# A change to a kernel

A Trainium2 kernel in raw Bass. Each change is traced through the code before it is run; then its result is given, and at the end why.

## The inputs

From the reference program:

~~~python
D_MODEL = 1024
BATCH = 1
SEQ = 512
DEPTH = 2
CHUNK = 64
HEAD_DIM = 64
CONV_WIDTH = 4
ROPE_THETA = 10000.0
EPS = 1e-6
N_BRANCH = 4
LRU_WIDTH = D_MODEL
LRU_BLOCKS = D_MODEL // HEAD_DIM
LRU_BLOCK = LRU_WIDTH // LRU_BLOCKS
LRU_C = 8.0
SSD_WIDTH = D_MODEL
SSD_HEAD_DIM = 64
SSD_HEADS = SSD_WIDTH // SSD_HEAD_DIM
SSD_GROUPS = 2
SSD_STATE = 128
SSD_CONV_CH = SSD_WIDTH + 2 * SSD_GROUPS * SSD_STATE
SWA_HEADS = D_MODEL // HEAD_DIM
SWA_KV_HEADS = 4
SWA_WIDTH = SWA_HEADS * HEAD_DIM
SWA_KV_WIDTH = SWA_KV_HEADS * HEAD_DIM
WINDOW = 128
WINDOW_CHUNKS = WINDOW // CHUNK
DIFF_HEADS = D_MODEL // (2 * HEAD_DIM)
DIFF_WIDTH = DIFF_HEADS * 2 * HEAD_DIM
Q_BLOCK = 128
IN_SIZES = (LRU_WIDTH, LRU_WIDTH,
            SSD_WIDTH, SSD_CONV_CH, SSD_HEADS,
            SWA_WIDTH, SWA_KV_WIDTH, SWA_KV_WIDTH, SWA_WIDTH,
            DIFF_WIDTH, DIFF_WIDTH, DIFF_WIDTH, DIFF_WIDTH,
            N_BRANCH * D_MODEL)
D_IN = sum(IN_SIZES)
~~~

The reference program's inputs, by name, type and shape:

~~~text
x: float32 [1, 512, 1024]
pre_norm_g: float32 [2, 1024]
w_in: float32 [2, 1024, 15376]
b_merge: float32 [2, 4096]
lru_conv_w: float32 [2, 4, 1024]
lru_conv_b: float32 [2, 1024]
lru_w_r: float32 [2, 16, 64, 64]
lru_b_r: float32 [2, 1024]
lru_w_i: float32 [2, 16, 64, 64]
lru_b_i: float32 [2, 1024]
lru_lambda: float32 [2, 1024]
ssd_conv_w: float32 [2, 4, 1536]
ssd_conv_b: float32 [2, 1536]
ssd_dt_bias: float32 [2, 16]
ssd_a_log: float32 [2, 16]
ssd_d: float32 [2, 16]
ssd_norm_g: float32 [2, 1024]
swa_sinks: float32 [2, 16]
diff_lq1: float32 [2, 64]
diff_lk1: float32 [2, 64]
diff_lq2: float32 [2, 64]
diff_lk2: float32 [2, 64]
diff_norm_g: float32 [2, 128]
w_branch: float32 [2, 4, 1024, 1024]
w_out: float32 [2, 1024, 1024]
post_norm_g: float32 [2, 1024]
~~~

## The kernel

This version passes the check below. Parts that the changes do not touch are left out, as marked.

~~~python
import math
from contextlib import ExitStack
import numpy as np
import concourse.bass as bass
from concourse import mybir
F32 = mybir.dt.float32
F16 = mybir.dt.float16
BF16 = mybir.dt.bfloat16
ACT = mybir.ActivationFunctionType
ALU = mybir.AluOpType
AX = mybir.AxisListType.X
P = 128
D = 1024
S = 512
L = 2
KT = D // P
ST = S // P
HD = 64
# ... lines 19 to 54 left out
SLOT = {(k, i): p for p, (k, i, _, _) in enumerate(PANELS)}
# ... lines 56 to 66 left out
DIFF0 = SLOT[("qd", 0)] + 5
DIFF_END = {DIFF0 + 4 * h + 5: h for h in range(4)}
# ... lines 69 to 76 left out
ROWS_OUT_AT = SUMS_IN + 5
ROWS_IN_AT = {SUMS_IN + 6: 0, SUMS_IN + 7: 1}
ROWS_IN_AT.update({SSD_SLOT[_q] + 3: _q + 2 for _q in range(6)})
# ... lines 80 to 86 stand in the diff
    "load0": 624, "lru_a2": 8, "lru_beta": 4, "lru_bw": 8, "lru_gates": 8, "lru_par": 1, "lru_v": 8, "lru_vv": 8,
    "lru_w": 8, "lru_ww": 8, "lru_y": 8, "m_acc": 24, "m_hi": 8, "m_lo": 8, "out_sq": 8, "pool_chain": 8,
    "post_in": 16, "pre_ss": 4, "rope_dma": 832, "rope_done": 13, "rope_hi": 26, "rope_lo": 26, "rope_sin": 13,
    "rope_stack": 576, "rows_in": 16, "second_in": 16, "sp_exp": 1, "sp_in": 1, "ssd_T": 8, "ssd_exp": 8, "ssd_g": 8,
    "ssd_mt": 8, "ssd_norm": 2, "ssd_out": 8, "ssd_read": 8, "ssd_ss": 2, "ssd_st": 6, "ssd_fall": 8, "ssd_x": 8,
    "ssd_y": 8, "step_in": 16, "sw_T": 16, "sw_Ta": 16, "sw_e": 16, "sw_m": 16, "sw_n": 16, "sw_o": 16, "sw_s": 16,
    "sw_vE": 3, "sw_y": 16, "tile_done": 160, "wbd_in": 64, "wbd_zero": 1, "x_new": 4, "xn_T": 16, "xn_ready": 4,
    "xt_done": 10, "xt_read": 10, "y_hi": 32, "y_lo": 32, "yb_hi": 8, "yb_lo": 8,
}
ENTERED_BY_PARTS = {"xn_T", "h_hi", "h_lo"}
# ... lines 97 to 104 stand in the diff
        return 8, 9
    if p in SSD_SLOT:
        return 11, 14
# ... lines 108 to 131 left out
K_ID, K_TRI, K_ONES, K_COS, K_SIN = 0, 128, 256, 384, 896
# ... lines 133 to 137 left out
def program(nc, x, w_in, w_branch, w_out, w_r, w_i, cols_a, cols_b, rows, post_g, consts, out):
    ctx = ExitStack()
    with ctx:
# ... lines 141 to 146 left out
        X = sb("X", [P, 11264])
        Y = sb("Y", [P, 8416])
# ... lines 149 to 152 left out
        K = sb("K", [P, K_KEPT])
# ... lines 154 to 161 left out
        PS = ctx.enter_context(nc.psum_tensor("PS", [P, 8, 512], F32))
        ident, tri, ones = (K[:, a:a + P] for a in (K_ID, K_TRI, K_ONES))
# ... lines 164 to 190 left out
        vD = [X[:, 6144 + 1024 * b:7168 + 1024 * b].bitcast(F16).rearrange("p (h c n) -> p h c n", h=2, c=ST) for b in range(2)]
# ... lines 192 to 195 left out
        qC = [Y[:, 3072 + 1024 * b:4096 + 1024 * b].bitcast(F16).rearrange("p (u c t n) -> p t u c n", u=2, c=8, t=2) for b in range(2)]
        qC_chunks = [Y[:, 3072 + 1024 * b:4096 + 1024 * b].bitcast(F16).rearrange("p (u c n) -> p u c n", u=2, c=8) for b in range(2)]
        gC = [Y[:, 5120 + 1024 * b:6144 + 1024 * b].rearrange("p (u s) -> p u s", u=2) for b in range(2)]
        wbd = Y[:, 3072:5120].rearrange("p (t r n) -> p t r n", t=8, r=2)
        dtw = Y[:, 2048:2176].rearrange("p (k n) -> p k n", k=KT)
        dtws = Y[:, 2176:2304].bitcast(F16).rearrange("p (h k n) -> p h k n", h=2, k=KT)
        seg = [Y[:, 3072:4096].rearrange("p (j l) -> p j l", j=8), M[:, 6:8, :].rearrange("p u (j l) -> p (u j) l", j=4)]
        est = Y[:, 4096:5120].rearrange("p (j l) -> p j l", j=8)
        xdt, xw, state, yt = (Y[:, 5120 + 512 * i:5632 + 512 * i].rearrange("p (j n) -> p j n", j=8) for i in range(4))
        gm = Y[:, 7168:7296]
        dtv, dta, cs, ecs, dend, cdec = (Y[:, 7296 + 64 * i:7360 + 64 * i].rearrange("p (c j) -> p c j", c=ST) for i in range(6))
        spw = Y[:, 7680:8400].rearrange("p (i n) -> p i n", n=72)
        ea = Y[:, 8400:8416]
# ... lines 209 to 216 stand in the diff
        pg = Y[:, 0:1024]
        Mseq = M[:, :, :].rearrange("p a b -> p (a b)").rearrange("p (s n) -> p s n", s=ST)
        rowsA, rowsB = X[0:A_N, 8192:8192 + P], X[0:B_N, 8192 + P:8192 + 2 * P]
        wo = X[:, 0:8192].bitcast(F16).rearrange("p (h k n) -> p h k n", h=2, k=KT)
# ... lines 221 to 227 left out
        drin = small[:, 48:52].rearrange("p (e t) -> p e t", e=2)
# ... lines 229 to 241 left out
        names = ["cols_in", "first_in", "step_in", "second_in", "rows_in", "first_turned", "first_cols", "first_hi",
# ... lines 243 to 245 left out
                 "cs_ready", "dec_ready", "lru_par", "conv_first", "lru_gates", "lru_a", "lru_v", "lru_w", "lru_a2",
                 "lru_vv", "lru_ww", "lru_beta", "lru_bw", "lru_y", "y_hi", "y_lo", "conv_tanh", "conv_silu",
# ... lines 248 to 259 stand in the diff
            if p < OUT0:
                return wsp[:, p % NB, h]
# ... lines 262 to 291 left out
        def start_tensor(pe, layer):
            pe.wait_ge(s["cols_in"], at("cols_in", 32, layer))
            pe.transpose(PS[:, 4, 0:A_N], rowsA, ident[0:A_N, 0:A_N])
            pe.transpose(PS[:, 5, 0:B_N], rowsB, ident[0:B_N, 0:B_N]).then_inc(s["first_turned"], 1)
# ... lines 296 to 329 left out
        def turned_lo(dve, layer, last):
            for k in range(KT):
                dve.wait_ge(s["h_hi"], at("h_hi", KT * last + k + 1, layer))
                tokens = late if last else early
                dve.scalar_tensor_tensor(out=hT[:, 1, k, tokens], in0=turned_at(k, last), scalar=colA[:, A_G + k:A_G + k + 1],
                                         in1=hT[:, 0, k, tokens], op0=ALU.mult, op1=ALU.subtract).then_inc(s["h_lo"], 1)
# ... lines 336 to 338 left out
        def _(sp):
# ... lines 340 to 348 left out
            sp.dma_start(Y[:, 0:K_N - K_KEPT], consts[:, K_KEPT:K_N]).then_inc(s["masks_in"], 16)
            sp.dma_start(K[:, K_COS:K_KEPT], consts[:, K_COS:K_KEPT]).then_inc(s["tables_in"], 16)
            def one_layer(layer, nxt):
# ... lines 352 to 363 left out
                def load_rows_of_sums(q):
# ... lines 365 to 369 left out
                        sp.wait_ge(s["lru_y"], at("lru_y", 8, layer))
                    if q >= 2:
# ... lines 372 to 377 stand in the diff
                        sp.wait_ge(s["cs_rows"], at("cs_rows", 1, layer))
                        sp.dma_start(sums[layer], csT).then_inc(s["rows_out"], 16)
                    if p in ROWS_IN_AT:
                        load_rows_of_sums(ROWS_IN_AT[p])
                    if p >= 4 and PANELS[p - 4][0] in ROTATED:
# ... lines 383 to 385 left out
                        for t, (own, other) in enumerate(((slice(0, HD), slice(HD, P)), (slice(HD, P), slice(0, HD)))):
# ... lines 387 to 389 left out
                                moves = ((kD[i % 2][other, t], kD[i % 2][own, t]), (kloD[i % 2][other, t], kloD[i % 2][own, t]))
                            else:
# ... lines 392 to 397 stand in the diff
                            sp.wait_ge(s["rope_done"], at("rope_done", rope_index(p - 2), layer))
                        for a, b in ((0, 32), (32, 0), (64, 96), (96, 64)):
# ... lines 400 to 416 left out
        def _(pe):
            pe.wait_ge(s["consts_in"], 16)
            start_tensor(pe, 0)
            def one_layer(layer, nxt):
                def mm(o, a, b, start, stop):
                    return pe.matmul(o, a, b, start=start, stop=stop, skip_group_check=True)
# ... lines 423 to 499 left out
                def before(p):
# ... lines 501 to 514 left out
                    if SWA0 < p <= SWA0 + 8:
                        for e in range(2):
                            n = 2 * (p - 1 - SWA0) + e
                            pe.wait_ge(s["sw_n"], at("sw_n", n + 1, layer))
                            if n >= 2:
                                pe.wait_ge(s["sw_y"], at("sw_y", n - 1, layer))
# ... lines 521 to 549 left out
                    if DIFF0 <= p < DIFF0 + 16:
                        for e in range(2):
                            n = 2 * (p - DIFF0) + e
                            h2, u, i = n // 8, (n // 4) % 2, n % 4
                            if n % 8 == 0:
                                pe.wait_ge(s["rope_stack"], at("rope_stack", stacked_after(6 + 2 * h2), layer))
# ... lines 556 to 562 stand in the diff
                                o = PS[:, 4 + 2 * e + t, 0:(i + 1) * P]
                                q, keys = qD[h2 % 2][:, t, u, i * P:i * P + P], slice(0, (i + 1) * P)
                                mm(o, q, kD[h2 % 2][:, t, u, keys], True, False)
                                mm(o, q, kloD[h2 % 2][:, t, u, keys], False, False)
                                last = mm(o[:, i * P + HD:i * P + P], maskQ, maskK[:, P + HD:PW], False, True)
                            last.then_inc(s["df_s"], 1)
                def between(p):
# ... lines 570 to 586 left out
                    if p in SSD_SLOT:
# ... lines 588 to 593 left out
                        if c > 0:
                            pe.wait_ge(s["ssd_st"], at("ssd_st", 3 * g + c, layer))
                            last = mm(PS[:, 6, :], CT[:, g, c * P:c * P + P], state.rearrange("p j n -> p (j n)"), True, True)
# ... lines 597 to 609 stand in the diff
                            n = 2 * (p - 1 - SWA0) + e
                            j, i = divmod(n, 4)
                            if n == 0:
                                pe.wait_ge(s["sw_vE"], at("sw_vE", 3, layer))
                            pe.wait_ge(s["sw_Ta"], at("sw_Ta", n + 1, layer))
                            for c in range(2):
                                keys = (vC if c else vE)[:, i, HD * j:HD * j + HD]
                                for t in range(2):
                                    o = PS[HD * t:HD * t + HD, 5 + 2 * e, 0:PW].rearrange("p (u n) -> p u n", u=2)[:, :, HD * c:HD * c + HD]
                                    last = mm(o, keys, sPT[:, e, 2 * c:2 * c + 2, HD * t:HD * t + HD], True, True)
                            last.then_inc(s["sw_o"], 1)
# ... lines 621 to 634 left out
                def middle(p):
                    if p in TURN_OF:
                        i = TURN_OF[p]
                        for u in range(2):
                            n = [8, 0, 2, 4, 6].index(i) * 2 + u
                            pe.wait_ge(s["conv_silu"], at("conv_silu", conv_tiles(SLOT[("conv", i)]) - 8 + 1 + u, layer))
                            if n == 0:
                                pe.wait_ge(s["dec_ready"], at("dec_ready", 1, layer))
# ... lines 643 to 648 left out
                            for q in range(ST):
                                last = pe.transpose(PS[:, 5 + 2 * u, q * P:q * P + P], src[:, q * P:q * P + P], ident)
                            last.then_inc(s["xt_done"], 1)
                    if p in SSD_END:
# ... lines 653 to 655 left out
                        for t in range(4):
                            for c in range(ST):
                                last = pe.transpose(PS[:, 4 + t, c * P:c * P + P], z[g][:, c, t * P:t * P + P], ident)
                            last.then_inc(s["ssd_T"], 1)
                def values(p):
                    if DIFF0 < p <= DIFF0 + 16:
# ... lines 662 to 678 stand in the diff
                        h2 = DIFF_END[p]
                        pe.wait_ge(s["df_n"], at("df_n", h2 + 1, layer))
                        for u in range(2):
                            wait_bank(2 * p + 2 + u)
                            for i in range(4):
                                last = pe.transpose(PS[:, (2 * p + 2 + u) % 4, P * i:P * i + P], dO[:, 4 * u + i, :], ident)
                            last.then_inc(s["df_nT"], 1)
# ... lines 686 to 694 left out
                def turn_last(k):
# ... lines 696 to 698 left out
                    pe.transpose(turned_at(k, 1), Mseq[:, 3, k * P:k * P + P], ident).then_inc(s["xn_T"], 1)
# ... lines 700 to 777 left out
        def _(act):
# ... lines 779 to 800 left out
            def one_layer(layer, nxt):
                def link(ins):
                    chain[0] += 1
                    ins.then_inc(s["act_chain"], 1)
                    act.wait_ge(s["act_chain"], chain[0])
# ... lines 806 to 812 left out
                def copy(o, i, scale=1.0):
                    return act.activation(o, i, ACT.Copy, scale=scale)
                def evacuate(p, u):
# ... lines 816 to 843 left out
                    elif kind in ROTATED:
# ... lines 845 to 849 left out
                        copy(rraw[:, u, :], bank, IWS if kind in ("kc", "kd") else IWS / 8).then_inc(s["act_free"], 1)
                    elif kind == "vd":
                        if i >= 2:
                            act.wait_ge(s["df_o"], at("df_o", 8 * (i - 1), layer))
                        copy(vD[i % 2][:, 0, 2 * u:2 * u + 2, :].rearrange("p c n -> p (c n)"), bank, IWS).then_inc(s["vd_hi"], 1)
                    elif kind == "vc":
                        copy(vC[:, 2 * u:2 * u + 2, :].rearrange("p c n -> p (c n)"), bank, IWS).then_inc(s["act_free"], 1)
                    elif kind == "out":
                        square = 3072 + S * (2 * i + u)
                        act.activation(Y[:, square:square + S], bank, ACT.Square, accum_out=part[:, i, u:u + 1]).then_inc(s["out_sq"], 1)
# ... lines 860 to 872 left out
                def exponentials(p):
                    if DIFF0 <= p < DIFF0 + 16:
                        for e in range(2):
# ... lines 876 to 881 stand in the diff
                            act.activation(dsum[:, e], dsum[:, e], ACT.Copy, scale=1.0 / PV_SCALE).then_inc(s["df_e"], 1)
                def local_turned(p):
                    if SWA0 < p <= SWA0 + 8:
                        for e in range(2):
                            n = 2 * (p - 1 - SWA0) + e
                            act.wait_ge(s["sw_T"], at("sw_T", n + 1, layer))
                            if n >= 2:
                                act.wait_ge(s["sw_o"], at("sw_o", n - 1, layer))
                            copy(sPT[:, e].rearrange("p g n -> p (g n)"), PS[:, 5 + 2 * e, :]).then_inc(s["sw_Ta"], 1)
                def before(p):
                    if p in SCAN_SLOT:
                        for u in range(2):
                            t = 2 * SCAN_SLOT[p] + u
                            act.wait_ge(s["lru_y"], at("lru_y", t + 1, layer))
                            copy(Y_HI[0][:, t, :], hbuf[:, u, :]).then_inc(s["y_hi"], 1)
# ... lines 897 to 926 left out
                def between(p):
# ... lines 928 to 938 left out
                    if p == MIXES_IN:
                        act.wait_ge(s["lam_e"], at("lam_e", 1, layer))
                        act.activation(lsum, lsum, ACT.Exp).then_inc(s["lam_e"], 1)
                    if p == SUMS_IN:
                        act.wait_ge(s["cs_done"], at("cs_done", 1, layer))
                        act.wait_ge(s["cs_ready"], at("cs_ready", 1, layer))
                        act.activation(ecs.rearrange("p c j -> p (c j)"), PS[:, 5, 0:64], ACT.Exp)
# ... lines 946 to 959 stand in the diff
                        for u in range(2):
                            act.wait_ge(s["df_y"], at("df_y", 2 * h2 + u + 1, layer))
                            if h2 == 0 and u == 0:
                                act.wait_ge(s["tile_done"], at("tile_done", 2 * (SLOT[("br", 7)] + 1), layer))
                            copy(Y_HI[1][:, 2 * h2 + u, :], dy[:, u, :]).then_inc(s["y_hi"], 1)
                    if p in TURN_OF:
                        i = TURN_OF[p]
                        for u in range(2):
# ... lines 968 to 970 left out
                            if i == 8:
                                copy(Bseq[:, :, P * u:P * u + P], src).then_inc(s["xt_read"], 1)
                            else:
                                t = (i + u) % 4
                                copy(xs[i // 4][:, :, P * t:P * t + P], src, 0.5).then_inc(s["xt_read"], 1)
                    if p in SSD_END:
                        g = SSD_END[p]
                        for t in range(4):
# ... lines 979 to 984 stand in the diff
                    if DIFF0 < p <= DIFF0 + 16:
                        for e in range(2):
                            n = 2 * (p - 1 - DIFF0) + e
                            act.wait_ge(s["df_o"], at("df_o", n + 1, layer))
                            copy(dO[:, n % 8, :], PS[:, 5 + 2 * e, 0:P], 1.0 / PV_SCALE)
                            if n >= 2:
                                act.wait_ge(s["df_or"], at("df_or", n - 1, layer))
                            act.activation(dsq[:, e], PS[:, 5 + 2 * e, 0:P], ACT.Square, scale=1.0 / PV_SCALE, accum_out=dss[:, (n // 8) % 2, n % 8:n % 8 + 1])\
                                .then_inc(s["df_or"], 1)
                    if p > 0 and PANELS[p - 1][0] in ROTATED:
                        rotated_hi(p)
                def head_root(p):
                    if p + 1 in DIFF_END:
                        h2 = DIFF_END[p + 1]
                        act.wait_ge(s["df_or"], at("df_or", 8 * h2 + 8, layer))
                        act.activation(dss[:, h2 % 2], dss[:, h2 % 2], ACT.Sqrt, scale=1.0 / P, bias=eps).then_inc(s["df_sq"], 1)
                        act.activation(small[:, 100:101], eps, ACT.Exp)
                def rotated_hi(p):
# ... lines 1003 to 1006 left out
                    if kind in ("qd", "kd") and i >= 2:
                        act.wait_ge(s["df_s"], at("df_s", 8 * (i - 1), layer))
# ... lines 1009 to 1011 left out
                    for t in range(2):
                        copy(dst[HD * t:HD * t + HD, t], by_chunks(kind, rcos[HD * t:HD * t + HD])).then_inc(s["rope_hi"], 1)
# ... lines 1014 to 1022 left out
                def after(p):
# ... lines 1024 to 1027 left out
                    if SWA0 < p <= SWA0 + 8:
                        for e in range(2):
                            n = 2 * (p - 1 - SWA0) + e
                            j, i = divmod(n, 4)
                            act.wait_ge(s["sw_y"], at("sw_y", n + 1, layer))
                            if n == 0:
                                act.wait_ge(s["tile_done"], at("tile_done", 2 * (SLOT[("br", 3)] + 1), layer))
                            copy(Y_HI[0][:, 2 * j:2 * j + 2, i * P:i * P + P], sy[:, e]).then_inc(s["y_hi"], 1)
                    if PANELS[p][0] == "br" and PANELS[p][1] >= 12:
                        i = PANELS[p][1] - 12
                        for u in range(2):
# ... lines 1039 to 1041 left out
                            copy(Y_HI[0][:, 2 * i + u, :], M[:, 2 * i + u, :], 1.0 / P).then_inc(s["m_hi"], 1)
                for p in range(NP):
                    decays(p)
                    exponentials(p)
                    local_turned(p)
                    if p > 0:
# ... lines 1048 to 1053 stand in the diff
                        for n in splits_in(p):
                            split_hi(n)
                    value_out(p)
# ... lines 1057 to 1082 left out
        def _(dve):
# ... lines 1084 to 1095 left out
            for k in range(KT):
                dve.wait_ge(s["whole_hi"], k + 1)
                dve.scalar_tensor_tensor(out=hT[:, 1, k, :], in0=whole_at(k), scalar=colA[:, A_G + k:A_G + k + 1],
                                         in1=hT[:, 0, k, :], op0=ALU.mult, op1=ALU.subtract).then_inc(s["whole_lo"], 1)
# ... lines 1100 to 1104 left out
            dve.tensor_copy(masks[:, :], Y[:, 0:3 * P]).then_inc(s["tables_cast"], 1)
            chain = [0]
            def one_layer(layer, nxt):
                def link(ins):
                    chain[0] += 1
                    ins.then_inc(s["dve_chain"], 1)
                    dve.wait_ge(s["dve_chain"], chain[0])
                def stt(o, a, c, b, op0, op1):
                    return dve.scalar_tensor_tensor(out=o, in0=a, scalar=c, in1=b, op0=op0, op1=op1)
                def tt(o, a, b, op):
                    return dve.tensor_tensor(o, a, b, op)
                def split_lo(n):
                    p = LOADS[n]
                    dve.wait_ge(s["hi_done"], at("hi_done", n, layer))
                    stt(split_part(p, 1), stage[:, n % NS], WS, split_part(p, 0), ALU.mult, ALU.subtract).then_inc(s["lo_done"], 1)
                def convolve(u, bank, taps, col, step):
# ... lines 1121 to 1123 left out
                    stt(cbuf[:, u, 3:S], bank[:, 0:S - 3], taps[:, col:col + 1], cbuf[:, u, 3:S], ALU.mult, ALU.add).then_inc(s["dve_free"], 1)
                def evacuate(p, u):
# ... lines 1126 to 1128 left out
                    if kind in ("ga", "z", "gc", "gd"):
# ... lines 1130 to 1135 left out
                        else:
                            if kind == "gc" and i >= 2 and u == 0:
                                dve.wait_ge(s["sw_y"], at("sw_y", 4 * (i - 1), layer))
                            dst, g, b = (gC if kind == "gc" else gD)[i % 2][:, u, :], G[:, u], bank
                        stt(dst, g, 1.0, b, ALU.add, ALU.mult).then_inc(s["dve_free"], 1)
# ... lines 1141 to 1147 left out
                    elif kind == "vd":
                        dve.wait_ge(s["vd_hi"], at("vd_hi", 2 * i + u + 1, layer))
                        hi, lo = (vD[i % 2][:, h, 2 * u:2 * u + 2, :].rearrange("p c n -> p (c n)") for h in range(2))
                        stt(lo, bank, IWS, hi, ALU.mult, ALU.subtract).then_inc(s["dve_free"], 1)
                    elif kind == "br":
# ... lines 1153 to 1161 left out
                        stt(dst, G[:, u], 1.0, bank, ALU.add, ALU.mult).then_inc(s["dve_free"], 1)
# ... lines 1163 to 1188 left out
                def scores_in(p):
# ... lines 1190 to 1201 left out
                    if DIFF0 <= p < DIFF0 + 16:
                        for e in range(2):
                            n = 2 * (p - DIFF0) + e
                            nk = (n % 4 + 1) * P
                            dve.wait_ge(s["df_s"], at("df_s", n + 1, layer))
                            dve.tensor_reduce(dm[:, e], PS[:, 4 + 2 * e:6 + 2 * e, 0:nk], AX, ALU.max, negate=True).then_inc(s["df_m"], 1)
                def decays(p):
                    if p in SSD_SLOT:
# ... lines 1210 to 1213 left out
                        tt(est, est, gm.unsqueeze(1).to_broadcast([P, 8, P]), ALU.mult).then_inc(s["ssd_mt"], 1)
                    if p in SSD_END:
# ... lines 1216 to 1219 left out
                        tt(z[g], z[g], grin.unsqueeze(2).to_broadcast([P, ST, S]), ALU.mult).then_inc(s["ssd_norm"], 1)
                def before(p):
                    if p > 0 and PANELS[p - 1][0] == "ga":
                        j = PANELS[p - 1][1]
                        for u in range(2):
                            t = 2 * j + u
                            dve.wait_ge(s["lru_a2"], at("lru_a2", t + 1, layer))
                            stt(vbuf[:, u, :], rbuf[:, u, :], 1.0, vbuf[:, u, :], ALU.add, ALU.mult).then_inc(s["lru_vv"], 1)
                            dve.wait_ge(s["lru_w"], at("lru_w", t + 1, layer))
                            stt(wbuf[:, u, :], wbuf[:, u, :], 1.0, cbuf[:, u, :], ALU.add, ALU.mult).then_inc(s["lru_ww"], 1)
                        dve.wait_ge(s["lru_ww"], at("lru_ww", 2 * j + 2, layer))
                    if p > 0 and PANELS[p - 1][0] == "conv":
                        i = PANELS[p - 1][1]
                        for u in range(2):
# ... lines 1234 to 1239 left out
                            else:
                                if n >= 6:
                                    dve.wait_ge(s["xt_done"], at("xt_done", n - 3, layer))
                                stt(wbuf[:, u, :], rbuf[:, u, :], 1.0, cbuf[:, u, :], ALU.add, ALU.mult).then_inc(s["conv_silu"], 1)
                    if SWA0 <= p < SWA0 + 8:
                        for e in range(2):
                            n = 2 * (p - SWA0) + e
                            dve.wait_ge(s["sw_e"], at("sw_e", n + 1, layer))
                            link(tt(srin[:, e], ssum[:, e], sd[:, e], ALU.add))
                            link(dve.reciprocal(srin[:, e], srin[:, e]))
                            tt(sE[:, e], sE[:, e], srin[:, e].unsqueeze(2).to_broadcast([P, 4, P]), ALU.mult)\
                                .then_inc(s["sw_n"], 1)
                    if DIFF0 <= p < DIFF0 + 16:
                        for e in range(2):
                            n = 2 * (p - DIFF0) + e
                            nk = (n % 4 + 1) * P
# ... lines 1256 to 1265 stand in the diff
                            n = 2 * (p - 1 - SWA0) + e
                            j, i = divmod(n, 4)
                            dve.wait_ge(s["sw_o"], at("sw_o", n + 1, layer))
# ... lines 1269 to 1272 left out
                            stt(sy[:, e], PS[:, 5 + 2 * e, 0:PW].rearrange("p (u n) -> p u n", u=2), 1.0 / P,
                                gC[j % 2][:, :, i * P:i * P + P], ALU.mult, ALU.mult).then_inc(s["sw_y"], 1)
                def scans(p):
                    if p in SCAN_SLOT:
                        for u in range(2):
# ... lines 1278 to 1282 left out
                            stt(hbuf[:, u, :], hbuf[:, u, :], 1.0 / 256, gbuf[:, u, :], ALU.mult, ALU.mult).then_inc(s["lru_y"], 1)
                def between(p):
                    if p == 0:
# ... lines 1286 to 1293 left out
                        stt(dta, dtv, -1.0, ea.unsqueeze(1).to_broadcast([P, ST, 16]), ALU.mult, ALU.mult).then_inc(s["dta_ready"], 1)
# ... lines 1295 to 1297 left out
                    if p == MIXES_IN:
# ... lines 1299 to 1303 left out
                        dve.tensor_reduce(lsum, prod, AX, ALU.add).then_inc(s["lam_e"], 1)
                        dve.wait_ge(s["lam_e"], at("lam_e", 2, layer))
# ... lines 1306 to 1318 left out
                    if p in SSD_SLOT:
# ... lines 1320 to 1332 left out
                        tt(yf, yf, PS[:, 4, :], ALU.add).then_inc(s["ssd_read"], 1)
# ... lines 1334 to 1336 left out
                        tt(z[g][:, c, :], z[g][:, c, :], yf, ALU.mult).then_inc(s["ssd_y"], 1)
                def middle(p):
                    if p in SSD_END:
                        g = SSD_END[p]
                        for t in range(4):
                            f = 4 * g + t
                            dve.wait_ge(s["yb_hi"], at("yb_hi", f + 1, layer))
                            stt(Y_LO[1][:, f, :], PS[:, 4 + t, :], colB[:, B_NG + f:B_NG + f + 1], Y_HI[1][:, f, :], ALU.mult, ALU.subtract)\
                                .then_inc(s["yb_lo"], 1)
                    if p in DIFF_END:
                        h2 = DIFF_END[p]
                        for u in range(2):
                            dve.wait_ge(s["df_nT"], at("df_nT", 2 * h2 + u + 1, layer))
                            if h2 > 0:
                                dve.wait_ge(s["y_lo"], at("y_lo", 24 + 2 * h2 - 1 + u, layer))
                            stt(dy[:, u, :], PS[:, (2 * p + 2 + u) % 4, :], ng2, gD[h2 % 2][:, u, :], ALU.mult, ALU.mult).then_inc(s["df_y"], 1)
                    if not (DIFF0 <= p < DIFF0 + 16 or SWA0 <= p < SWA0 + 8):
                        rotated(p)
                def rotated(p):
                    if p > 0 and PANELS[p - 1][0] in ROTATED:
# ... lines 1357 to 1369 stand in the diff
                        dve.wait_ge(s["df_sq"], at("df_sq", h2 + 1, layer))
                        link(dve.reciprocal(drs, dss[:, h2 % 2]))
                        tt(dO, dO, drs.unsqueeze(2).to_broadcast([P, 8, P]), ALU.mult).then_inc(s["df_n"], 1)
                def after(p):
                    if PANELS[p][0] == "br" and PANELS[p][1] >= 12:
                        i = PANELS[p][1] - 12
                        for u in range(2):
                            dve.wait_ge(s["m_hi"], at("m_hi", 2 * i + u + 1, layer))
                            stt(Y_LO[0][:, 2 * i + u, :], M[:, 2 * i + u, :], 1.0 / P, Y_HI[0][:, 2 * i + u, :], ALU.mult, ALU.subtract)\
                                .then_inc(s["m_lo"], 1)
                for p in range(NP):
# ... lines 1381 to 1383 left out
                    attention = DIFF0 <= p < DIFF0 + 16 or SWA0 <= p < SWA0 + 8
# ... lines 1385 to 1390 left out
                        rotated(p)
                    local_gated(p)
# ... lines 1393 to 1398 stand in the diff
                        for n in splits_in(p):
# ... lines 1400 to 1406 stand in the diff
                    if p >= OUT0:
                        q = p - OUT0
# ... lines 1409 to 1412 left out
                        def gained(u):
                            half_q = slice(S * u, S * u + S)
                            tt(Mseq[:, q, half_q], PS[:, (2 * p + u) % 4], pg[:, half_q], ALU.mult).then_inc(s["dve_free"], 1)
# ... lines 1416 to 1418 left out
                        tt(ss[:, q:q + 1], part[:, q, 0:1], part[:, q, 1:2], ALU.add).then_inc(s["fin_sum"], 1)
# ... lines 1420 to 1428 left out
                        if nxt:
                            stt(xres[:, q, :], Mseq[:, q, :], rin[:, q:q + 1], xres[:, q, :], ALU.mult, ALU.add).then_inc(s["x_new"], 1)
# ... lines 1431 to 1443 left out
        def _(pool):
            def one_layer(layer, nxt):
                def tt(o, a, b, op):
                    return pool.tensor_tensor(o, a, b, op)
                def rope(p):
# ... lines 1449 to 1452 left out
                    tt(rswap, rswap, sinT.unsqueeze(1).to_broadcast([P, 2, S]), ALU.mult).then_inc(s["rope_sin"], 1)
                def rotated_lo(p):
# ... lines 1455 to 1460 left out
                    for t in range(2):
                        own = slice(HD * t, HD * t + HD)
                        dst = {"kc": kloC[own, t], "qc": rlo[own], "qd": rlo[own], "kd": kloD[i % 2][own, t]}[kind]
                        tt(by_chunks(kind, dst), by_chunks(kind, rcos[own]), hi[own, t], ALU.subtract).then_inc(s["rope_lo"], 1)
# ... lines 1465 to 1468 left out
                for p in range(NP):
                    if p > 0 and PANELS[p - 1][0] == "ga":
                        j = PANELS[p - 1][1]
                        pool.wait_ge(s["lru_beta"], at("lru_beta", j + 1, layer))
                        for u in range(2):
                            t = 2 * j + u
                            pool.wait_ge(s["lru_ww"], at("lru_ww", t + 1, layer))
                            tt(wbuf[:, u, :], wbuf[:, u, :], vbuf[:, u, :], ALU.mult).then_inc(s["lru_bw"], 1)
                    if p in SSD_SLOT:
# ... lines 1478 to 1482 left out
                        if c == 0:
                            pool.wait_ge(s["xt_read"], at("xt_read", 6 + 4 * g, layer))
                            pool.wait_ge(s["dec_ready"], at("dec_ready", 1, layer))
# ... lines 1486 to 1490 left out
                        tt(xdt, xv, head(dtv[:, c, hs]), ALU.mult).then_inc(s["pool_chain"], 1)
                        tt(yt, xv, head(rowp[:, R_D + 8 * g:R_D + 8 * g + 8]), ALU.mult)
                        pool.wait_ge(s["pool_chain"], at("pool_chain", q + 1, layer))
                        tt(xw, xdt, head(dend[:, c, hs]), ALU.mult).then_inc(s["ssd_x"], 1)
# ... lines 1495 to 1497 left out
                    if p in SCAN_SLOT:
                        for u in range(2):
                            t = 2 * SCAN_SLOT[p] + u
                            pool.wait_ge(s["y_hi"], at("y_hi", t + 1, layer))
                            tt(Y_LO[0][:, t, :], hbuf[:, u, :], Y_HI[0][:, t, :], ALU.subtract).then_inc(s["y_lo"], 1)
# ... lines 1503 to 1511 left out
                    if SWA0 < p <= SWA0 + 8:
                        for e in range(2):
# ... lines 1514 to 1516 left out
                            tt(Y_LO[0][:, 2 * j:2 * j + 2, i * P:i * P + P], sy[:, e], Y_HI[0][:, 2 * j:2 * j + 2, i * P:i * P + P],
                               ALU.subtract).then_inc(s["y_lo"], 1)
                    if p - 1 in DIFF_END:
                        h2 = DIFF_END[p - 1]
                        for u in range(2):
                            pool.wait_ge(s["y_hi"], at("y_hi", 24 + 2 * h2 + u + 1, layer))
# ... lines 1523 to 1579 left out
~~~

## The check

Each version is built for the chip and then run in the instruction-level simulator with its race detector on. The run must end, and the outputs must be finite and agree with the reference within bounds. A version can fail by a data race, a semaphore race, a deadlock, NaN or inf, wrong values, a read of memory that it has not written, or a refusal by the build. The simulator fills memory that was never written with NaN and refuses most reads of bytes that still belong to an earlier tile. The race detector takes semaphore waits and drains, with what follows from them, as order. Queue order serves between TensorE's matmuls and transposes, except in the row-tile case below; on another engine it does not order a compute instruction's write after an earlier compute instruction's read, whatever the distance. It also counts as data races, when nothing orders them, two engines on one PSUM bank and 32-partition quadrant, reads included; two matmuls from different row tiles of one tiling mode into one bank and quadrant; and two Pool instructions in which different Q7 cores both read or both write the same 16 partitions, the cores being counted from each operand's start partition. A wait on an engine's compute instruction covers its earlier compute instructions. Most reads of SBUF or PSUM bytes last written under another tensor's name are refused, padding included.

## Change 1, to the kernel above

~~~diff
--- before.py
+++ after.py
@@ -80,7 +80,7 @@
 MIXES_IN = SLOT[("ga", 2)]
 PER_LAYER = {
     "act_free": 60, "cols_in": 32, "conv_first": 20, "conv_silu": 12, "conv_tanh": 12, "cs_done": 1, "cs_ready": 1,
-    "dec_ready": 1, "df_T": 32, "df_Tl": 32, "vd_hi": 8, "df_Tr": 32, "df_a": 32, "df_e": 32, "df_m": 32, "df_n": 4, "df_nT": 8, "df_o": 32,
+    "dec_ready": 1, "df_lo": 32, "vd_hi": 8, "df_hi": 32, "df_turned0": 256, "df_turned1": 256, "df_a": 32, "df_e": 32, "df_m": 32, "df_n": 4, "df_nT": 8, "df_o": 32,
     "df_or": 32, "df_s": 32, "df_sq": 4, "df_y": 8, "dt_raw": 1, "cs_rows": 1, "rows_out": 16, "seg_in0": 64, "seg_in1": 64, "dta_ready": 1, "dve_free": 100,
     "fin_ss": 4, "fin_sum": 4, "first_cols": 2, "first_hi": 2, "first_in": 16, "first_lo": 2, "first_par": 3,
     "first_turned": 1, "gate_ready": 32, "h_hi": 16, "h_lo": 16, "hi_done": 79, "lam_e": 2, "lo_done": 79,
@@ -97,8 +97,6 @@
 def at(name, n, layer):
     return (layer - (name in ENTERED_BY_PARTS)) * PER_LAYER[name] + n
 def product_steps(p):
-    if DIFF0 <= p < DIFF0 + 16:
-        return 12, 15
     if PANELS[p][0] == "ga":
         return 8, 15
     if p in SSD_END:
@@ -209,8 +207,7 @@
         inter = Y[:, 7680:8192].rearrange("p (j n) -> p j n", j=8)
         csT = Y[0:HD, 7680:7808]
         dE = Y[:, 0:2048].rearrange("p (e t n) -> p e t n", e=2, t=2)
-        dA = Y[:, 2048:3072].rearrange("p (e n) -> p e n", e=2)
-        dPT = Y[:, 3072:4096].bitcast(F16).rearrange("p (e h n) -> p e h n", e=2, h=2)
+        dH, dPT = (Y[:, a:a + 1024].bitcast(F16).rearrange("p (e n) -> p e n", e=2) for a in (2048, 3072))
         dO = Y[:, 4096:5120].rearrange("p (n e) -> p n e", n=8)
         dy = Y[:, 5120:6144].rearrange("p (u s) -> p u s", u=2)
         dsq = Y[:, 8192:8320].bitcast(BF16).rearrange("p (e n) -> p e n", e=2)
@@ -248,12 +245,13 @@
                  "xt_done", "xt_read", "rope_dma", "rope_sin", "rope_done", "rope_hi", "rope_lo", "rope_stack",
                  "ssd_x", "ssd_g", "ssd_exp", "ssd_mt", "ssd_y", "ssd_read", "ssd_out", "ssd_st",
                  "ssd_ss", "ssd_norm", "ssd_T", "yb_hi", "yb_lo", "sw_vE", "sw_s", "sw_m", "sw_e", "sw_n", "sw_T",
-                 "sw_Ta", "sw_o", "sw_y", "lam_e", "df_s", "df_m", "df_e", "df_a", "df_T", "df_Tr", "df_Tl", "vd_hi", "df_o", "df_or",
+                 "sw_Ta", "sw_o", "sw_y", "lam_e", "df_s", "df_m", "df_e", "df_a", "df_hi", "df_lo", "df_turned0", "df_turned1", "vd_hi", "df_o", "df_or",
                  "df_sq", "df_n", "df_nT", "df_y", "m_acc", "m_hi", "m_lo", "out_sq", "fin_sum", "fin_ss", "x_new",
                  "pre_ss", "cs_rows", "rows_out", "seg_in0", "seg_in1", "ssd_fall"]
         s = {n: ctx.enter_context(nc.semaphore(n)) for n in kept + names}
         load = [s["load0"], s["load1"]]
         seg_in = [s["seg_in0"], s["seg_in1"]]
+        df_turned = [s["df_turned0"], s["df_turned1"]]
         x_in = [s["x_in0"], s["x_in1"], s["x_in2"], s["x_in3"]]
         early, late = slice(0, 3 * P), slice(3 * P, S)
         def split_part(p, h):
@@ -372,6 +370,16 @@
                         sp.wait_ge(s["ssd_exp"], at("ssd_exp", q - 1, layer))
                     row = 16 * c + 8 * g
                     sp.dma_start(seg[q % 2], sums[layer:layer + 1, row:row + 8, :].to_broadcast([P, 8, P])).then_inc(seg_in[q % 2], 16)
+                def turn_differences(p):
+                    for e in range(2):
+                        n = 2 * (p - DIFF0) + e
+                        halves = 2 * (n % 4 + 1) * P
+                        sp.wait_ge(s["df_hi"], at("df_hi", n + 1, layer))
+                        sp.wait_ge(s["df_lo"], at("df_lo", n + 1, layer))
+                        if n >= 2:
+                            sp.wait_ge(s["df_o"], at("df_o", n - 1, layer))
+                        sp.dma_start_transpose(dPT[:, e, 0:halves].rearrange("p (b n) -> p b n", n=P), dH[:, e, 0:halves])\
+                            .then_inc(df_turned[e], 16)
                 for p in range(2, NP):
                     load_panel(p)
                     if p == ROWS_OUT_AT:
@@ -392,6 +400,8 @@
                                 moves = (((qC if kind == "qc" else qD)[i % 2][other, t], by_chunks(kind, rlo[own])),)
                             for o, a in moves:
                                 sp.dma_start(o, a).then_inc(s["rope_stack"], 16)
+                    if DIFF0 <= p - 2 < DIFF0 + 16:
+                        turn_differences(p - 2)
                     if PANELS[p - 2][0] in ROTATED:
                         sp.wait_ge(s["act_free"], at("act_free", act_frees(2 * (p - 2) + 1), layer))
                         if rope_index(p - 2) > 0:
@@ -556,7 +566,7 @@
                             if n == 0:
                                 pe.wait_ge(s["sw_y"], at("sw_y", 16, layer))
                             if n >= 2:
-                                pe.wait_ge(s["df_Tl"], at("df_Tl", n - 1, layer))
+                                pe.wait_ge(s["df_e"], at("df_e", n - 1, layer))
                             if n >= 4:
                                 pe.wait_ge(s["df_or"], at("df_or", n - 3, layer))
                             for t in range(2):
@@ -597,13 +607,6 @@
                         if c < 3:
                             last = mm(PS[:, 5, :], Bseq[:, c, g * P:g * P + P], xw.rearrange("p j n -> p (j n)"), True, True)
                         last.then_inc(s["ssd_out"], 1)
-                    if DIFF0 <= p < DIFF0 + 16:
-                        for e in range(2):
-                            n = 2 * (p - DIFF0) + e
-                            pe.wait_ge(s["df_a"], at("df_a", n + 1, layer))
-                            for b in range(n % 4 + 1):
-                                last = pe.transpose(PS[:, 4 + 2 * e, P * b:P * b + P], dA[:, e, P * b:P * b + P], ident)
-                            last.then_inc(s["df_T"], 1)
                 def local_out(p):
                     if SWA0 < p <= SWA0 + 8:
                         for e in range(2):
@@ -662,17 +665,17 @@
                         for e in range(2):
                             n = 2 * (p - 1 - DIFF0) + e
                             h2, u, i = n // 8, (n // 4) % 2, n % 4
-                            pe.wait_ge(s["df_Tr"], at("df_Tr", n + 1, layer))
                             if n % 8 == 0:
                                 pe.wait_ge(s["dve_free"], at("dve_free", dve_frees(2 * SLOT[("vd", h2)] + 1), layer))
                             if n + 2 < 32:
                                 pe.wait_ge(s["df_e"], at("df_e", n + 3, layer))
-                            pe.wait_ge(s["df_Tl"], at("df_Tl", n + 1, layer))
+                            pe.wait_ge(df_turned[e], at("df_turned0", 16 * (n // 2 + 1), layer))
                             for b in range(i + 1):
-                                o, keys, chans = PS[:, 5 + 2 * e, 0:P], slice(P * b, P * b + P), slice(P * u, P * u + P)
-                                mm(o, dPT[:, e, 0, keys], vD[h2 % 2][:, 0, b, chans], b == 0, False)
-                                mm(o, dPT[:, e, 0, keys], vD[h2 % 2][:, 1, b, chans], False, False)
-                                last = mm(o, dPT[:, e, 1, keys], vD[h2 % 2][:, 0, b, chans], False, b == i)
+                                o, chans = PS[:, 5 + 2 * e, 0:P], slice(P * u, P * u + P)
+                                high, low = (dPT[:, e, P * k:P * k + P] for k in (b, b + i + 1))
+                                mm(o, high, vD[h2 % 2][:, 0, b, chans], b == 0, False)
+                                mm(o, high, vD[h2 % 2][:, 1, b, chans], False, False)
+                                last = mm(o, low, vD[h2 % 2][:, 0, b, chans], False, b == i)
                             last.then_inc(s["df_o"], 1)
                 def head_turned(p):
                     if p in DIFF_END:
@@ -876,6 +879,8 @@
                             n = 2 * (p - DIFF0) + e
                             nk = (n % 4 + 1) * P
                             act.wait_ge(s["df_m"], at("df_m", n + 1, layer))
+                            if n >= 2:
+                                act.wait_ge(s["df_lo"], at("df_lo", n - 1, layer))
                             act.activation(dE[:, e, 0, 0:nk], PS[:, 4 + 2 * e, 0:nk], ACT.Exp, bias=dm[:, e, 0:1], accum_out=dsum[:, e, 0:1])
                             link(act.activation(dE[:, e, 1, 0:nk], PS[:, 5 + 2 * e, 0:nk], ACT.Exp, bias=dm[:, e, 1:2],
                                                 accum_out=dsum[:, e, 1:2]))
@@ -946,14 +951,6 @@
                         link(act.activation(cdec.rearrange("p c j -> p (c j)"), PS[:, 6, 0:64], ACT.Exp))
                         act.activation(dend.rearrange("p c j -> p (c j)"), dend.rearrange("p c j -> p (c j)"), ACT.Exp)\
                             .then_inc(s["dec_ready"], 1)
-                    if DIFF0 <= p < DIFF0 + 16:
-                        for e in range(2):
-                            n = 2 * (p - DIFF0) + e
-                            nk = (n % 4 + 1) * P
-                            act.wait_ge(s["df_T"], at("df_T", n + 1, layer))
-                            if n >= 2:
-                                act.wait_ge(s["df_o"], at("df_o", n - 1, layer))
-                            copy(dPT[:, e, 0, 0:nk], PS[:, 4 + 2 * e, 0:nk]).then_inc(s["df_Tr"], 1)
                 def middle(p):
                     if p - 1 in DIFF_END:
                         h2 = DIFF_END[p - 1]
@@ -979,6 +976,15 @@
                             f = 4 * g + t
                             act.wait_ge(s["ssd_T"], at("ssd_T", f + 1, layer))
                             copy(Y_HI[1][:, f, :], PS[:, 4 + t, :], colB[:, B_NG + f:B_NG + f + 1]).then_inc(s["yb_hi"], 1)
+                def differences_hi(p):
+                    if DIFF0 <= p < DIFF0 + 16:
+                        for e in range(2):
+                            n = 2 * (p - DIFF0) + e
+                            nk = (n % 4 + 1) * P
+                            act.wait_ge(s["df_a"], at("df_a", n + 1, layer))
+                            if n >= 2:
+                                act.wait_ge(df_turned[e], at("df_turned0", 16 * (n // 2), layer))
+                            copy(dH[:, e, 0:nk], dE[:, e, 0, 0:nk]).then_inc(s["df_hi"], 1)
                 def value_out(p):
                     if p in DIFF_END:
                         act.wait_ge(s["df_nT"], at("df_nT", 2 * DIFF_END[p] + 2, layer))
@@ -1048,6 +1054,7 @@
                         for n in splits_in(p):
                             split_hi(n)
                     before(p)
+                    differences_hi(p)
                     evacuate(p, 0)
                     if p == 0:
                         evacuate(p, 1)
@@ -1256,10 +1263,8 @@
                             dve.wait_ge(s["df_e"], at("df_e", n + 1, layer))
                             link(dve.reciprocal(drin[:, e], dsum[:, e]))
                             link(tt(drin[:, e, 1:2], drin[:, e, 1:2], nlam, ALU.mult))
-                            if n >= 2:
-                                dve.wait_ge(s["df_T"], at("df_T", n - 1, layer))
-                            link(dve.tensor_scalar(dA[:, e, 0:nk], dE[:, e, 0, 0:nk], drin[:, e, 0:1], None, ALU.mult))
-                            stt(dA[:, e, 0:nk], dE[:, e, 1, 0:nk], drin[:, e, 1:2], dA[:, e, 0:nk], ALU.mult, ALU.add).then_inc(s["df_a"], 1)
+                            link(dve.tensor_scalar(dE[:, e, 0, 0:nk], dE[:, e, 0, 0:nk], drin[:, e, 0:1], None, ALU.mult))
+                            stt(dE[:, e, 0, 0:nk], dE[:, e, 1, 0:nk], drin[:, e, 1:2], dE[:, e, 0, 0:nk], ALU.mult, ALU.add).then_inc(s["df_a"], 1)
                 def local_gated(p):
                     if SWA0 < p <= SWA0 + 8:
                         for e in range(2):
@@ -1357,13 +1362,13 @@
                         n = rope_index(p - 1)
                         dve.wait_ge(s["rope_sin"], at("rope_sin", n + 1, layer))
                         tt(rcos, rcos, rswap, ALU.add).then_inc(s["rope_done"], 1)
-                def turned_low(p):
+                def differences_lo(p):
                     if DIFF0 <= p < DIFF0 + 16:
                         for e in range(2):
                             n = 2 * (p - DIFF0) + e
                             nk = (n % 4 + 1) * P
-                            dve.wait_ge(s["df_Tr"], at("df_Tr", n + 1, layer))
-                            tt(dPT[:, e, 1, 0:nk], PS[:, 4 + 2 * e, 0:nk], dPT[:, e, 0, 0:nk], ALU.subtract).then_inc(s["df_Tl"], 1)
+                            dve.wait_ge(s["df_hi"], at("df_hi", n + 1, layer))
+                            tt(dH[:, e, nk:2 * nk], dE[:, e, 0, 0:nk], dH[:, e, 0:nk], ALU.subtract).then_inc(s["df_lo"], 1)
                 def head_norm(p):
                     if p in DIFF_END:
                         h2 = DIFF_END[p]
@@ -1393,6 +1398,7 @@
                     if attention:
                         for n in splits_in(p):
                             split_lo(n)
+                    differences_lo(p)
                     evacuate(p, 0)
                     if p == 0:
                         evacuate(p, 1)
@@ -1400,7 +1406,6 @@
                             split_lo(n)
                     between(p)
                     middle(p)
-                    turned_low(p)
                     if p > 0:
                         evacuate(p, 1)
                     after(p)
~~~

### Trace

1. The hunks, in order.
- `PER_LAYER`: `df_T`, `df_Tl`, `df_Tr` go; `df_hi`, `df_lo` (32) and `df_turned0/1` (256) come.
- `product_steps`: the `12, 15` case for the DIFF panels is removed.
- Views: `dA` goes; `dH` (Y 2048:3072) and `dPT` (Y 3072:4096) are F16 `[P, 2, 1024]`.
- Semaphore names and the list `df_turned`.
- SP: `turn_differences` with `dma_start_transpose`, called for `p - 2`.
- PE: scores wait on `df_e` instead of `df_Tl`; the transposes into banks 4 and 6 go; `values` waits on `df_turned[e]` and takes `high`, `low`.
- ACT: new `df_lo` wait; PSUM copy removed; `differences_hi` added.
- DVE: in-place work on `dE[:, e, 0]`; `turned_low` becomes `differences_lo`, moved earlier.

2. Counts. Each DIFF panel gives n = 2(p−DIFF0)+e, 32 per layer, so `df_hi` and `df_lo` reach 32. Each `df_turned[e]` gets 16 DMAs × 16 = 256. PE waits `16 * (n // 2 + 1)`: 16 for n=0,1, 144 for n=16, 256 for n=31. ACT waits `16 * (n // 2)`: 16 for n=2, the DMA of n−2. Can two DMAs share one `df_turned[e]` in flight? DMA n needs `df_hi` n+1, which follows ACT's wait on DMA n−2, and it needs `df_o` n−1, which follows PE's wait. Both waits on the earlier count come first. One name fewer than four is removed and four are added, a net of one semaphore.

3. The transpose operands. The Trainium skill, "DMA: Bandwidth & Descriptors", requires an HWDGE queue, an SBUF destination, a 2-byte dtype, partitions in multiples of 16 and 32-byte alignment. SP issues it, both sides are F16 with 128 partitions. `dPT` starts at byte 12288 of Y, e=1 at 14336, both multiples of 32. `halves` is 256, 512, 768, 1024 for n%4 = 0..3, never above the row of 1024. All printed transposes come from SP, so there is one stream. How the builder treats a 3-D destination is not printed and the Trainium skill does not say; the verdict does not rest on it.

4. Values. For i=2, nk=384: hi is `dH` 0:384, lo 384:768, so blocks 0..2 are hi and 3..5 lo. `k in (b, b + i + 1)` gives (0,3), (1,4), (2,5). For i=3 the last is block 7, columns 896:1024. With `dPT[p, b, n] = dH[n, 128b+p]`, partitions are keys and columns queries, as the removed PE transposes gave. The hi part is the F16 cast of the same scaled difference, and lo is `dE − hi`. Every column that the DMA reads is written first: `copy(dH[:, e, 0:nk]…)` and `tt(dH[:, e, nk:2 * nk]…)`, both under Y.

5. `dE[:, e, 0]`. ACT's Exp of n+2 overwrites it. Readers of n: DVE `tensor_scalar` and `stt`, ACT hi copy, DVE lo `tt`. The new `act.wait_ge(s["df_lo"], … n - 1)` covers the lo `tt`, the earlier DVE instructions, and through DVE's wait on `df_hi` the ACT copy. The in-place `tensor_scalar` is linked to `stt`. The lo `tt` reads `stt`'s result after `df_hi` n+1, which follows `df_a` n+1. Closed by those waits.

6. `dH` and `dPT` reuse. Hi copy n=2 writes `dH[:,0,0:384]` over what DMA 0 read; ACT waits `df_turned0` ≥ 16 first, and DVE inherits this through `df_hi`. DMA n writes `dPT[:, e]` after `df_o` n−1, the last matmul reading n−2. For n=0,1: `dPT` lies on `qC`, read by the SWA scores. PE's `sw_y` ≥ 16 wait at n=0 precedes `df_s`, `df_m`, `df_e`, `df_a`, `df_hi`, which SP waits on. Across layers the DMAs of n=30,31 are awaited by PE before `df_o` 32.

7. PSUM, after the wait changed from `df_Tl` to `df_e`. Scores n write banks 4+2e and 5+2e. Bank 4+2e was last read for n−2 by `tensor_reduce` and by the first Exp. `df_e` n−1 comes from the ACT Copy after both Exps, and ACT waited `df_m` n−1, so both readers are covered. Bank 5+2e also holds `values` output. PE order: panel of n=4 runs scores 4,5, then `values` 2,3. `values` 0 was issued in the panel before, and its ACT readers increment `df_or` 1, which `df_or` n−3 = 1 awaits. `values` n waits `df_e` n+3, the Exp of n+2 on the same bank. Can `values` 30 start over Exp 30? It waits on DMA 30, which follows `df_e` 31. Can `values` 30 meet ACT's read of `values` 28 in bank 5? For 30 there is no `df_e` wait, since 32 < 32 is false. DMA 30 follows `df_hi` 31, issued in ACT's panel DIFF0+15 before `value_out` of that same panel, which reads `values` 28. So the DMA chain does not cover it.

8. Following that gap. `values` 28 runs in PE's panel DIFF0+15 and `values` 30 in panel DIFF0+16, both to `PS[:, 5, 0:P]`. ACT's `value_out(DIFF0+15)` reads bank 5 and increments `df_or` 29. PE's `df_or` waits are in the scores only, the last being 27 and 28 for n=30,31. In the old code the ACT copy that incremented `df_Tr` 31 sat in `between(p)`; its place relative to `value_out(p)` is in left-out lines, but the printed loop has `value_out(p)` after `evacuate(p, 0)` and the splits. If `between` stood before it, the old `df_Tr` wait did not cover the read either, and another path did: PE's panel DIFF0+16 products wait for freed banks and for split weights, and ACT's `split_hi` and `evacuate` of panel DIFF0+16 follow `value_out(DIFF0+15)`. Those waits, and the position of `values` in PE's panel, are left out, and the removed `12, 15` steps may shift that position. The printed lines neither close this nor show it open. DVE's `turned_low` came late in the panel as well, but waited only on `df_Tr`.

9. Deadlock. SP blocks in iteration p+2 on `df_hi`/`df_lo` of panel p, after `load_panel(p+2)` and the `rope_stack` moves. Those need ACT's and DVE's early panel-p work only, plus `df_o` n−1 from `values` n−2, which PE issues in panel p. That needs DMA n−2 (iteration p+1) and `df_e` n+1, from `exponentials(p)`. ACT's `differences_hi(p)` waits on DMAs of panel p−1, issued in iteration p+1, ahead. The rope swap DMAs of panel p now queue behind `values` of panel p; they already waited on `act_free` 2p+1 of that panel, and their consumers `rope(p)` and `rotated` work on the panel before. DVE `differences_lo(p)` waits on ACT, which waits on `df_a` from DVE's earlier `before(p)`. `exponentials(p+1)` waits on `df_lo` from DVE panel p. No cycle appears in the printed lines.

10. Weighing. Counts, indices, operand rules and the SBUF reuse all close on printed waits. The riskiest new access is the DMA write to `dPT[:, e]`, closed by `sp.wait_ge(s["df_o"], … n - 1)`, with the `dH` overwrite closed by ACT's `df_turned[e]` wait. The open points are the bank 5/7 reuse at n=30,31, which depends on left-out waits, and the builder's handling of the SBUF-to-SBUF transpose. Neither is shown to fail, so the forecast is a pass, with a PSUM race or a build refusal as the next most likely outcomes.

Verdict before the run: it passes the check (chance of passing: 57 in 100).

### Result

The version failed with a data race.

~~~text
PsumBankConflict: PSUM bank conflict (core 0): PE WRITE(PS) and the earlier Activation READ(PS) both use PSUM bank 5, partitions 0-31, and nothing orders them: the earlier instruction is Activation instruction #701 and engine PE is only synchronized with Activation instructions through #697.
Prior Instruction I-14668 : ACT Activation wait:S[df_or]>=27 out=[dt.bfloat16@Y_set+16384:[[16832, 128], [1, 128]], dt.float32@small_set+121:[[141, 128], [1, 1]]] in=[dt.float32@PS_set+2560:[[4096, 128], [1, 128]], 0, 0.125, 0] func=ActivationFunctionType.Square  update:S[df_or]++1
Current Instruction I-6238 :  PE Matmult wait:S[df_turned0]>=256 out=[dt.float32@PS_set+2560:[[4096, 128], [1, 128]]] in=[dt.float16@X_set+14464:[[22528, 128], [1, 128]], dt.float16@Y_set+6144:[[16832, 128], [1, 128]]] start_tensor_calc=True stop_tensor_calc=False tile_size=(128, 128) tile_position=(0, 0) 
~~~

## Trying a fix

Step 8 left this fault open: the Activation Square of n=28 waits `df_or` 27, and the Matmult waiting `df_turned0` 256 is `values` 30 in bank 5. PE needs `df_or` 29 there, and 30 in bank 7 for n=31, where the `df_e` wait is skipped.

~~~diff
--- before.py
+++ after.py
@@ -670,4 +670,6 @@
                             if n + 2 < 32:
                                 pe.wait_ge(s["df_e"], at("df_e", n + 3, layer))
+                            else:
+                                pe.wait_ge(s["df_or"], at("df_or", n - 1, layer))
                             pe.wait_ge(df_turned[e], at("df_turned0", 16 * (n // 2 + 1), layer))
                             for b in range(i + 1):
~~~

For n=30 and 31 PE now waits for the Squares of 28 and 29, which also cover the earlier `dO` copies of both banks. Smaller n keep `df_e` n+3, which follows the previous panel's `value_out`. The awaited counts come from panel `DIFF0 + 15`, so no printed cycle arises, and no total changes. A hidden fault in later panels or layer 1, resting on left-out waits, is the main risk; a pass is likely. Chance of passing: 83 in 100.

The patched version passed the check.

The run passes, the race is gone and no later one shows; the patched version was not run on a chip. Waiting for `df_or` 29 and 30 cures the fault by ordering the two overwrites after the reads. It gives up no part of the change, only the unsafe overlap on the last two trips. The message showed bank 5; the bank 7 half was not tested alone, though the code has the same gap there.

## Why change 1 failed

Two engines on one PSUM bank and quadrant need an order between them; the Trainium skill, "PSUM — Partial Sum Buffer", says that a collision raises `PSUM_COLLISION` and mostly gives readers wrong data. Before the change `df_Tr` gave it: ACT raised that in `between(p)`, after `value_out(p)`, whereas `differences_hi(p)` runs before it. The matmul can also overwrite a result before it is read, so a chip is exposed too, subject to timing (not run).

The trace in hindsight. Step 7 found the reported pair and concluded "So the DMA chain does not cover it." Step 8 then let it go: "its place relative to `value_out(p)` is in left-out lines". That is false. With the diff's lines, ACT's loop is printed without a gap from `decays(p)` to `value_out(p)`, and `between(p)` is not in that stretch, so it runs later. The old `df_Tr` wait therefore did cover the read.

Step 8 instead supposed "another path did", through unseen bank and weight waits, and nothing printed supported that. The message shows no such path. Step 10 repeated the error with "depends on left-out waits" and forecast a pass, where a removed cover pointed to a data race.

The second suspicion, a build refusal of the transpose, did not come true: the patched version keeps `dma_start_transpose` and builds. The deciding counts in steps 2 and 7 hold.

To carry over. When a change replaces a wait or moves the instruction that increments it, compare the old and new increments' positions in the producer engine's order and list the reads and writes that only the old one covered. Where a later access reuses that memory, another path must order it, or a wait must be added. Do this for the last trips in particular, where a guard such as `if n + 2 < 32` drops the usual wait.
